# A change to a kernel

A Trainium2 kernel in raw Bass. Each change is traced through the code before it is run; then its result is given, and at the end why.

## The inputs

From the reference program:

~~~python
D_MODEL = 1024
BATCH = 1
SEQ = 1024
DEPTH = 1
MEM_LEN = 256
EXPAND = 2
D_MIX = EXPAND * D_MODEL
GLA_HEADS = 4
GLA_HEAD_K = 128
GLA_HEAD_V = 256
GLA_KEY_WIDTH = GLA_HEADS * GLA_HEAD_K
GLA_VAL_WIDTH = GLA_HEADS * GLA_HEAD_V
GLA_LOWRANK = 16
GLA_GATE_TAU = 16.0
HGRN_HEADS = 4
HGRN_HEAD_DIM = 128
HGRN_WIDTH = HGRN_HEADS * HGRN_HEAD_DIM
LB_FLOOR = 1e-30
XATTN_HEADS = 4
XATTN_HEAD_DIM = 128
XATTN_WIDTH = XATTN_HEADS * XATTN_HEAD_DIM
SPLIT_SIZES = (GLA_KEY_WIDTH, GLA_KEY_WIDTH, GLA_VAL_WIDTH, GLA_LOWRANK,
               HGRN_WIDTH, HGRN_WIDTH, HGRN_WIDTH,
               XATTN_WIDTH,
               D_MIX)
D_IN_PROJ = 6160
CHUNK = 16
NORM_EPS = 1e-6
GRID_W = 64
CTX_LEN = 256
N_MIXERS = 2
N_CONV_LAYERS = (DEPTH + N_MIXERS - 1) // N_MIXERS
N_DELTA_LAYERS = DEPTH // N_MIXERS
CONV_WIDTH = 31
DN_HEADS = 8
DN_HEAD_DIM = D_MODEL // DN_HEADS
DN_SHORT_CONV = 5
DN_CHUNK = 64
N_DIRS = 2
DN_QKV = 3 * D_MODEL
FFN_HIDDEN = 4 * D_MODEL
EPS = 1e-6
def setup_inputs(seed=0):
    out = dict(first_inputs(seed))
    for name, value in second_inputs(seed + 1).items():
        if name != "x":
            out[name + "_2"] = value
    return out
def setup_inputs(seed=0):
    import zlib
    import numpy as np
    out = dict(_drawn_inputs(seed))
    spreads = {}
    factors = {'gla_b_gate': 3.319,
     'norm1_g_2': 8.0,
     'norm2_g_2': 17.492,
     'final_g_2': 19.491,
     'conv_b_pw1_2': 8.0,
     'conv_b_dw_2': 8.0,
     'conv_ln_g_2': 23.051,
     'conv_ln_b_2': 23.63,
     'conv_b_pw2_2': 40.894}
    for name, (base, spread) in spreads.items():
        noise = np.random.default_rng([zlib.crc32(name.encode()), seed]).standard_normal(out[name].shape)
        drawn = base * np.exp(spread * noise) if base else spread * noise
        out[name] = __import__('jax').numpy.asarray(drawn.astype(out[name].dtype))
    for name, factor in factors.items():
        out[name] = (out[name] * factor).astype(out[name].dtype)
    return out
~~~

## The kernel

This version passes the check below. Parts that the changes do not touch are left out, as marked.

~~~python
from collections import Counter
from contextlib import ExitStack
import numpy as np
import concourse.bass as bass
from concourse import mybir
F32 = mybir.dt.float32
F32R = mybir.dt.float32r
U8 = mybir.dt.uint8
ALU = mybir.AluOpType
ACT = mybir.ActivationFunctionType
AXX = mybir.AxisListType.X
T = 1024
# ... lines 13 to 19 left out
NSEG = T // SEG
TAPS = 31
PAD = TAPS // 2
SEGP = SEG + 2 * PAD
NG = 4
GT = 4
HG = 8
NH = 2 * GT
NW = 4
# ... lines 29 to 35 stand in the diff
                "w2_out": 0.75},
        "pool": {"ptap": 1.45, "split": 2.5}}
AHEAD = 2.5
# ... lines 39 to 42 left out
VECS = [("norm_w", 8), ("b_gate", 4), ("gla_nw", 2), ("lb", 4), ("hgrn_nw", 1), ("mem_nw", 8), ("x_nw", 1),
        ("fin_w", 8), ("c", 8), ("b_mod", 48), ("n1", 8), ("n2", 8), ("fin_g", 8), ("b_pw1", 16),
        ("w_dw", 8 * TAPS), ("b_dw", 8), ("ln_g", 8), ("ln_b", 8), ("b_pw2", 8)]
# ... lines 46 to 50 left out
def unit_plan():
    plan = [("glr",)]
    for h in range(4):
        plan += [("gq", h), ("gk", h), ("gv", h, 0), ("gv", h, 1)]
        if h == 0:
            plan += [("mk", i) for i in range(4)] + [("mv", i) for i in range(4)]
    for p in range(2):
        for h in (2 * p, 2 * p + 1):
            plan += [("hq", h), ("hf", h)]
# ... lines 60 to 68 stand in the diff
    mlp = [[], []]
    for h in range(2):
        mlp[h] += [("w1", i, h) for i in range(GT)]
        for g in range(AHEAD_GROUPS):
            if g + 1 < AHEAD_GROUPS:
                mlp[h] += [("w1", (g + 1) * GT + i, h) for i in range(GT)]
            elif h:
                mlp[h] += [("w1", (g + 1) * GT + i, 2) for i in range(GT)]
            mlp[h] += [("w2", g, j, h) for j in range(4)]
    plan += [("pw2", f, 0) for f in range(8)] + mlp[0][:-4]
    plan += [("pw2", f, 1) for f in range(8)] + mlp[0][-4:] + mlp[1]
    for g in range(AHEAD_GROUPS, HG):
        if g + 1 < HG:
            plan += [("w1", (g + 1) * GT + i, 2) for i in range(GT)]
        plan += [("w2", g, j, 2) for j in range(4)]
    return plan
# ... lines 85 to 91 stand in the diff
        self.items, self.n = items, 0
class Plan:
    def __init__(self):
        self.order, self.nth, self.kinds = [], {}, Counter()
        self.use, self.uses, self.ended = {}, Counter(), {}
        self.square, self.before_conv, self.after_conv = {}, {}, set()
        self.now = {"pe": 0.0, "dve": 0.0, "pool": 0.0}
    def piece(self, kind, *a):
        for eng in ("dve", "pool"):
            if kind in COST[eng]:
                self.now[eng] = max(self.now[eng], 0 if kind in ("tap", "ptap") else self.now["pe"]) + COST[eng][kind]
        self.kinds[kind] += 1
        self.nth[(kind,) + a] = self.kinds[kind]
        self.order.append((kind,) + a)
    def take(self, ring, *name):
        bank = ring.items[ring.n % len(ring.items)]
        ring.n += 1
        self.uses[bank] += 1
        self.use[name] = (bank, self.uses[bank])
def make_plan():
    P = Plan()
    piece, take = P.piece, P.take
    G, S, O = Ring([0, 1, 2]), Ring([3, 4]), Ring([6, 7])
    n_units = len(UNITS)
    loaded, split, ended = [4], [0], P.ended
    at_unit = [0]
    now = P.now
    lanes = {"dve": [], "pool": []}
    hi_by, ahead = ["act"], [AHEAD]
    def u_split():
# ... lines 122 to 128 stand in the diff
        loaded[0] += 1
    def u_advance(j):
        while loaded[0] < min(n_units, j + NW) and loaded[0] - NW in ended:
            u_load()
# ... lines 133 to 138 stand in the diff
        u_advance(j)
        return j
    def u_done(j, *name):
        ended[j] = name
        u_advance(at_unit[0] - 1)
    bg, bg2 = [], []
    credit, rate, turn = [0.0], [0.5], [0]
    def tick(us):
        credit[0] += rate[0] * us
        while credit[0] >= 1.0 and (bg or bg2):
            credit[0] -= 1.0
            step()
        if not (bg or bg2):
            credit[0] = min(credit[0], 1.0)
        now["pe"] += us
        for lane in lanes:
            while lanes[lane] and now[lane] < now["pe"] + ahead[0]:
                lane_step(lane)
    def lane_add(lane, work):
        if not lanes[lane]:
            now[lane] = max(now[lane], now["pe"])
        lanes[lane].append(work)
    def lane_step(lane):
        try:
            next(lanes[lane][0])
        except StopIteration:
            lanes[lane].pop(0)
    def lanes_step():
        lane_step(min((x for x in lanes if lanes[x]), key=lambda x: now[x]))
# ... lines 168 to 175 left out
    def drain(upto=0):
        while len(bg) > upto:
            step()
        while bg2 and not upto:
            step_in(bg2)
# ... lines 181 to 189 left out
    def project(kind, out, n, before=None):
# ... lines 191 to 207 left out
    hi_by[0] = "pool"
# ... lines 209 to 212 left out
        for _ in range(4):
# ... lines 214 to 260 left out
    S = Ring([3, 4, 5])
# ... lines 262 to 265 left out
        for _ in range(LATER[0]):
            yield
        piece("scale", n, hh)
        for _ in range(LATER[1]):
# ... lines 270 to 359 left out
    for h in range(4):
        if h:
            project(("gq", h), "q_out", h, lambda: drain(1))
# ... lines 363 to 377 left out
    for p in range(2):
        for i in range(2):
            n = 4 + 2 * p + i
            project(("hq", n - 4), "q_out", n, lambda: drain(1 if i == 0 else 0))
# ... lines 382 to 387 left out
    for h in range(4):
        project(("xq", h), "q_out", 8 + h, lambda: drain(1))
# ... lines 390 to 393 left out
    def oi_load(e):
# ... lines 395 to 431 left out
        if (which, h) not in sq["last"]:
# ... lines 433 to 477 left out
    drain()
# ... lines 479 to 485 left out
    B = Ring([0, 1, 2, 3, 4, 5])
    ring[0] = B
    S = O
# ... lines 489 to 498 left out
        for _ in range(WAIT[0] + h):
# ... lines 500 to 504 left out
        for _ in range(WAIT[1]):
# ... lines 506 to 524 left out
    drain()
    P.before_conv = {b: max((n for n in P.use if P.use[n][0] == b), key=lambda n: P.use[n][1]) for b in (4, 5)}
    B = Ring([0, 1, 2, 3])
# ... lines 528 to 550 left out
    def together(kinds, names):
        js = [u_get(*kind) for kind in kinds]
        for name in names:
            take(B, *name)
# ... lines 555 to 557 left out
    def own_norm(h):
        piece("r1_dg", h)
        for _ in range(8):
            yield
        take(S, "r1_row", h)
        piece("r1_row", h)
        for _ in range(3):
            yield
        for f in range(8):
            piece("pre", f, h)
            yield
    def means(h):
        take(S, "mean", h)
        left = list(range(8))
        while left:
            ready = [f for f in left if (f, h) in co_done and (now["pe"] > co_done[f, h] + LATE or len(co_done) == 8 + 8 * h)]
            if ready:
                f = min(ready, key=lambda f: co_done[f, h])
                left.remove(f)
                piece("mean", f, h, len(left))
                now["pe"] += 4 * PASS
            yield
    def normed(h):
        take(S, "ysum", h)
# ... lines 582 to 603 stand in the diff
            if f:
                piece("z_lo", h, f - 1)
            yield
        piece("z_lo", h, 7)
    def conv_norm(h):
        yield from means(h)
        yield from normed(h)
    hi_by[0] = "act"
    bg.append(between_blocks(1))
# ... lines 613 to 615 left out
    for h in range(2):
        for f in range(8):
            while not up_free[(8 * h + f) % 10]:
                lanes_step()
            up_free[(8 * h + f) % 10] = False
            if f == 0 and h == 0:
                names = [("pa", 0, 0), ("pg", 0, 0)]
                together(names, names)
            else:
# ... lines 625 to 641 stand in the diff
            for _ in range(taps.get(n, 0)):
                if lanes["dve"]:
                    lane_step("dve")
# ... lines 645 to 652 stand in the diff
        def done(f):
            piece("pw2", f, h)
# ... lines 655 to 660 left out
        for f in range(2, 8):
            if f == 7:
                ahead[0] = 0.0
            product("pw2", f, h)
            done(f)
        ahead[0] = AHEAD
    def before_mlp(h):
# ... lines 668 to 670 left out
        for _ in range(WAIT[2]):
# ... lines 672 to 709 left out
    while not all((f, 1) in co_done for f in range(8)):
        lanes_step()
    drain()
    B = Ring([0, 1, 2, 3, 4, 5])
# ... lines 714 to 716 left out
    drain()
# ... lines 718 to 722 left out
    def last_norm(h):
        for _ in range(WAIT[0] + h):
# ... lines 725 to 728 left out
        for _ in range(WAIT[2]):
# ... lines 730 to 732 left out
        for k in range(8):
            piece("final", h, k)
    for g in range(AHEAD_GROUPS, HG):
# ... lines 736 to 740 left out
        else:
            sq["last"] = {}
            out_pair("w2", "w2_out", g, 0, (4,))
            out_halves("w2", "w2_out", g, (4,), lambda: bg.append(last_norm(0)))
            drain()
            bg.append(last_norm(1))
            drain()
# ... lines 748 to 750 left out
class Signals(dict):
# ... lines 752 to 756 left out
class Waits:
    def __init__(self, eng):
        self.eng, self.seen = eng, {}
    def wait_ge(self, sem, count):
# ... lines 761 to 767 stand in the diff
        base = [16512]
        END = 229344
        def at(name, cols, dt, off):
            assert off + cols * size[dt] <= END, (name, off + cols * size[dt] - END)
            return nc.alloc_sbuf_tensor_at(name, [128, cols], dt, offset=off)
        def take(name, cols, dt=F32):
            o = base[0]
            base[0] += (cols * size[dt] + 31) // 32 * 32
            return at(name, cols, dt, o)
        P = make_plan()
        nth, use, ended = P.nth, P.use, P.ended
        sig = Signals(nc, es)
        BANKS = [es.enter_context(nc.psum_tensor(f"B{i}", [128, 512], F32))[:, :] for i in range(8)]
        full = [sig[f"full{i}"] for i in range(8)]
        taken = [sig[f"taken{i}"] for i in range(8)]
        K4 = 4096
        hb0 = base[0]
        HB = take("HB", 2 * 8 * T, F32R)
        WH = take("WH", NW * 1024, F32R)
        wl0 = base[0]
        WL = take("WL", NW * 1024, F32R)
        RAW = at("RAW", NW * 1024, F32, wl0)
# ... lines 790 to 797 left out
        x0 = base[0]
# ... lines 799 to 846 left out
        MV = at("MV", 1024, F32, o + 5 * K4)
        PP = at("PP", 768, F32, o + 6 * K4)
        PT = at("PT", 512, F32, o + 6 * K4 + 3072)
        sets = [[at(f"set{i}{n}", 1024, F32, res0 + (3 * i + a) * K4) for a, n in enumerate("qkg")] for i in range(2)]
        TB = at("TB", 1024, F32, res0 + 6 * K4)
        AB = at("AB", 1024, F32, res0 + 7 * K4)
# ... lines 853 to 856 left out
        def decay(n, l, hh):
            if l == 0:
                return half(sets[n % 2][2], hh)
            o = 512 * hh + sum(256 >> i for i in range(l - 1))
            return TB[:, o:o + (256 >> (l - 1))]
        xo = x0 + K4
        GA = [at(f"GA{i}", 1024, F32, xo + i * K4) for i in range(2)]
        OI = [at(f"OI{i}", 1024, F32, xo + (2 + i) * K4) for i in range(2)]
        MX = [(at(f"MXH{i}", 1024, F32R, xo + (4 + 2 * i) * K4), at(f"MXL{i}", 1024, F32R, xo + (5 + 2 * i) * K4))
              for i in range(NM_)]
        MACC = [at(f"MACC{i}", 512, F32, xo + 14 * K4 + i * 2048) for i in range(2)]
        MRAW = at("MODRAW", 1536, F32, xo + 14 * K4 + 4096)
        ACC = {1: at("ACC1", 1024, F32, xo + 2 * K4), 2: at("ACC2", 1024, F32, xo + 3 * K4)}
        SQ = {1: [at(f"SQP{i}", 512, F32, xo + i * 2048) for i in range(4)]}
        SQ[2] = SQ[1]
        DG = at("DG", 1024, F32, xo + 14 * K4)
        TM = [at(f"TM{i}", 512, F32, xo + 6 * K4 + i * 2048) for i in range(4)]
        UPW = NSEG // 2 * SEGP
# ... lines 875 to 891 stand in the diff
            return ACC[3][:, :] if which == 3 else cut(ACC[which], h)
        def seg(b):
# ... lines 894 to 896 left out
        def tap(f, h, k):
            return seg(up_of(f, h)[:, :])[:, :, k:k + SEG]
        def wcol(f, k):
            return vcol("w_dw", f * TAPS + k)
        FIN = [at(f"FIN{i}", 1024, F32, hb0 + i * K4) for i in range(8)]
        SQ[4] = [at(f"SQ4{i}", 512, F32, hb0 + i * 2048) for i in range(4)]
# ... lines 903 to 908 stand in the diff
        for p in P.order:
            if p[0] == "turn_o":
# ... lines 911 to 914 left out
        fin_n = {p[1:]: i for i, p in enumerate(p for p in P.order if p[0] == "rms")}
        def wait_full(w, *name):
            b, i = use[name]
            w.wait_ge(full[b], i)
        def wait_taken(w, *name):
            b, i = use[name]
# ... lines 921 to 927 stand in the diff
        def wait_x_done(w):
            w.wait_ge(sig["x_lo"], 8)
            w.wait_ge(sig["x_add0"], 3)
            w.wait_ge(sig["x_add1"], 3)
        def pe_program(pe):
            w = Waits(pe)
            def start(name, first=True):
# ... lines 935 to 937 left out
                if name in P.after_conv:
# ... lines 939 to 948 stand in the diff
                        w.wait_ge(sig["x_lo"], k + 1)
                    else:
                        w.wait_ge(sig[f"x_hi{k % 2}"], k // 2 + 1)
                else:
                    kind = {1: ("m1_hi", "m1_lo"), 2: ("z_hi", "z_lo"), 3: ("m2_hi", "m2_lo")}[gen][part]
                    w.wait_ge(sig[kind], nth[kind, h, k])
            def proj(j, k, nk, names):
# ... lines 956 to 958 left out
                for n, (a, part) in enumerate(((hi, 0), (hi, 1), (lo, 0))):
# ... lines 960 to 1086 left out
            def turn_o(n, hh, f):
# ... lines 1088 to 1129 left out
            def wo(j, k, nk, names, g, f):
# ... lines 1131 to 1177 left out
            def r1_row(h):
# ... lines 1179 to 1185 left out
            def ysum(f, h):
# ... lines 1187 to 1191 left out
                i.then_inc(done if f == 7 else sig["ysum"], 1)
            def ln_row(h):
                row(("ln_row", h), LNDG[h][:, :], "ln_r")
            work = dict(proj=proj, x_sum=x_sum, x_row=x_row, m_sum=m_sum, m_row=m_row, mk=mk, mv=mv, values=values,
# ... lines 1196 to 1200 left out
            for kind, *a in P.order:
                if kind in work:
                    work[kind](*a)
# ... lines 1204 to 1211 left out
        def wait_product(w, h):
            wait_full(w, "pg", 7, h)
        def wait_conv_over(w):
            w.wait_ge(sig["taps_end"], P.kinds["taps_end"])
            w.wait_ge(sig["ptap"], P.kinds["ptap"])
        def wait_mixers_done(w):
            wait_full(w, "turn_o", 11, 1, 0)
# ... lines 1219 to 1223 left out
        def set_free(w, n):
            if n < 2:
                wait_x_done(w)
            elif n < 10:
                wait_full(w, "o", n - 2, 7)
            else:
                wait_full(w, "x_score", n - 2, 7)
# ... lines 1231 to 1242 stand in the diff
        def wait_own_norm(w, f, h):
            w.wait_ge(sig["pre"], nth["pre", f, h])
        osq_n = {p[1:]: i + 1 for i, p in enumerate(p for p in P.order if p[0] in ("chunk", "x_value"))}
        added = {}
        for p in P.order:
            if p[0] == "sq_add":
                added.setdefault((p[1], p[3]), []).append(p[1:])
        pool_taps = [p[1:] for p in P.order if p[0] == "ptap"]
        def square_ready(w, which, f, h):
            if which < 3:
                wait_taken(w, "wo_out", 3, f, h)
                w.wait_ge(sig["mix_m"], nth["mix", 15, 1])
# ... lines 1255 to 1265 stand in the diff
                wait_taken(w, "w2_out", HG - 1, f, h)
        def act_program(ac):
# ... lines 1268 to 1270 left out
            def x_hi_lo(k):
                if k % 2 == 0:
                    w.wait_ge(sig[f"d_x{k}"], 16)
# ... lines 1274 to 1280 stand in the diff
            def x_square(k):
                w.wait_ge(sig[f"d_x{k}"], 16)
# ... lines 1283 to 1365 left out
            def chunk(n, c):
# ... lines 1367 to 1370 left out
                if n:
                    wait_full(w, "turn_o", n - 1, c // 4, 1 if n <= 4 else 0)
                copy(OSB[:, c * dv:(c + 1) * dv], BANKS[b][:, 0:dv]).then_inc(taken[b], 1)
                squares_of(n, c, dv)
            def turn_o(n, hh, f):
                b, i = use["turn_o", n, hh, f]
                m = ot_n[n, hh, f]
                wait_full(w, "turn_o", n, hh, f)
# ... lines 1379 to 1391 left out
            def x_value(n, t):
# ... lines 1393 to 1395 left out
                wait_full(w, "turn_o", n - 1, t // 4, 0)
# ... lines 1397 to 1414 left out
            def sq(which, f, h):
# ... lines 1416 to 1420 left out
                ac.activation(SQ[which][i][:, :], rh(f, h), ACT.Square, **kw).then_inc(sig["sq"], 1)
# ... lines 1422 to 1430 left out
            def m2_hi(h, k):
# ... lines 1432 to 1437 left out
                ac.activation(hb(0, k, h), TN[h][k % 2][:, :], ACT.Identity,
                              bias=modcol[:, 24 + k:25 + k]).then_inc(sig["m2_hi"], 1)
            def glu(f, h):
                b, i = use["pg", f, h]
                n = 8 * h + f
                wait_full(w, "pg", f, h)
# ... lines 1444 to 1448 left out
            def pre(f, h):
                if f == 7:
                    wait_taken(w, "r1_row", h)
                else:
                    w.wait_ge(sig["pre_x"], nth["pre", f, h] - h)
                w.wait_ge(sig["gbv"], 1)
# ... lines 1455 to 1461 stand in the diff
                    wait_out_product(w)
                ac.activation(seg(CO[h][f][:, :]), tap(f, h, 0), ACT.Identity, scale=wcol(f, 0),
                              bias=vcol("b_dw", f)).then_inc(sig["ptap0"], 1)
            def ptap(f, h, k):
                n = pool_taps.index((f, h, k))
                if n >= 2:
                    w.wait_ge(sig["ptap"], n - 1)
                ac.activation(seg(PR[n % 2][:, :]), tap(f, h, k), ACT.Copy, scale=wcol(f, k)).then_inc(sig["ptap_act"], 1)
            def ysq(f, h):
                if f == 7:
                    wait_taken(w, "mean", h)
# ... lines 1473 to 1479 stand in the diff
                    w.wait_ge(sig["ysum"], nth["ysum", f - 4, h] - h)
                ac.activation(YT[h][f % 4][:, :], CO[h][f][:, :], ACT.Square).then_inc(sig["ysq"], 1)
            def z_hi(h, f):
                c = CO[h][f][:, :]
                if f == 7:
                    wait_taken(w, "ln_row", h)
                else:
# ... lines 1487 to 1496 stand in the diff
                n = nth["hid", i, h]
# ... lines 1498 to 1503 left out
                if h:
# ... lines 1505 to 1511 stand in the diff
            work = dict(x_hi_lo=x_hi_lo, split=split, x_square=x_square, x_row=x_row, m_square=m_square, m_row=m_row,
                        mk_out=mk_out, mv_out=mv_out, gate_up=gate_up, gate_log=gate_log, gate_exp=gate_exp, v_out=v_out,
                        bounds=bounds, forget=forget, turn_k=turn_k, chunk=chunk, turn_o=turn_o, x_score=x_score,
                        x_turn=x_turn, x_value=x_value, silu_c=silu_c, mix=mix, sq_first=sq_first, sq=sq, m1_hi=m1_hi,
                        m2_hi=m2_hi, glu=glu, pre=pre, ptap0=ptap0, ptap=ptap, ysq=ysq, z_hi=z_hi, hid=hid)
            w.wait_ge(sig["d_vec"], 16)
            w.wait_ge(sig["d_ident"], 16)
            for kind, *a in P.order:
                if kind in work:
                    work[kind](*a)
        def dve_program(dv):
# ... lines 1523 to 1734 left out
            def sq_add(which, f, h):
# ... lines 1736 to 1741 left out
                tt(acc, acc, SQ[which][i][:, :], ALU.add).then_inc(sig["sq_add"], 1)
# ... lines 1743 to 1778 left out
            def m1_lo(h, k):
                w.wait_ge(sig["m1_hi"], nth["m1_hi", h, k])
                stt(hb(1, k, h), TM[(8 * h + k) % 4][:, :], modcol[:, k:k + 1], hb(0, k, h).bitcast(F32), ALU.add,
# ... lines 1782 to 1791 stand in the diff
                times_row(TN[h][k % 2][:, :], k, h, A2[:, k:k + 1], "n3_row", 8 * h + k, "m2_mul")
            def m2_lo(h, k):
                w.wait_ge(sig["m2_hi"], nth["m2_hi", h, k])
                stt(hb(1, k, h), TN[h][k % 2][:, :], modcol[:, 24 + k:25 + k], hb(0, k, h).bitcast(F32), ALU.add,
                    ALU.subtract).then_inc(sig["m2_lo"], 1)
            def glu(f, h):
                b, i = use["pa", f, h]
                n = 8 * h + f
                wait_full(w, "pa", f, h)
                wait_taken(w, "pg", f, h)
# ... lines 1802 to 1807 left out
            def tap_(f, h, k):
                n = nth["tap", f, h, k]
                acc, src = sums[k % 2], tap(f, h, k)
                if k == 0:
                    up_ready(w, f, h)
                if k < 2:
                    if n <= 2:
                        wait_taken(w, *P.before_conv[4 + k])
                    elif k == 0:
                        w.wait_ge(sig["tap"], n - 1)
                    else:
                        w.wait_ge(sig["taps_end"], nth["taps_end", f, h] - 1)
                    if k == 0:
                        i = ts(acc, src, wcol(f, 0), vcol("b_dw", f), ALU.mult, ALU.add)
# ... lines 1822 to 1834 stand in the diff
                i.then_inc(sig["tap"], 1)
            def taps_end(f, h):
                co = CO[h][f][:, :]
                w.wait_ge(sig["tap"], nth["tap", f, h, TAPS - 1])
                tt(co, co, BANKS[5], ALU.add).then_inc(sig["taps_end"], 1)
            def r1_dg(h):
                w.wait_ge(sig["n1_pow"], 2 * h + 1)
                wait_out_product(w)
                if h:
                    wait_full(w, "r1_row", 0)
                tt(*spread_of(DGR[:, :], hs(R1, h), 4), ALU.mult).then_inc(sig["r1_dg"], 1)
            def pre(f, h):
                b, i = use["r1_row", h]
                wait_full(w, "r1_row", h)
# ... lines 1849 to 1860 left out
            def ln_r(h):
                b, i = use["ysum", h]
# ... lines 1863 to 1869 stand in the diff
                tt(*spread_of(LNDG[h][:, :], hs(RV, h), 4), ALU.mult).then_inc(sig["ln_r"], 1)
            def z_mul(h, f):
                b, i = use["ln_row", h]
                c = CO[h][f][:, :]
                wait_full(w, "ln_row", h)
                w.wait_ge(sig["ysq"], nth["ysq", f, h])
# ... lines 1876 to 1883 stand in the diff
                tt(GBV, modcol[:, 16:24], vcols("b_pw2", 8), ALU.mult).then_inc(sig["gbv"], 1)
            def a2():
# ... lines 1886 to 1894 left out
                stt(rh(f, h), BANKS[b], modcol[:, 16 + f:17 + f], rh(f, h), ALU.mult, ALU.add).then_inc(taken[b], 1)
            def n3_sum(h):
# ... lines 1897 to 1906 stand in the diff
                n = nth["hid", i, h]
                w.wait_ge(sig["hid_relu"], n)
# ... lines 1909 to 1928 left out
            def final(h, k):
# ... lines 1930 to 1932 left out
                stt(rh(k, h), rh(k, h), vcol("fin_g", k), BANKS[b], ALU.mult,
                    ALU.mult).then_inc(taken[b] if k == 7 else sig["final"], 1)
            work = dict(x_hi_lo=x_hi_lo, x_square=x_square, mask=mask, x_sum=x_sum, x_diag=x_diag, m_square=m_square,
# ... lines 1936 to 1939 left out
                        m1_lo=m1_lo, m2_mul=m2_mul, m2_lo=m2_lo, glu=glu, tap=tap_, taps_end=taps_end,
                        r1_dg=r1_dg, pre=pre, ysub=ysub, ln_r=ln_r, z_mul=z_mul, z_lo=z_lo, gbv=gbv, a2=a2, pw2=pw2, n3_sum=n3_sum, n3_row=n3_row, hid=hid,
                        w2_out=w2_out, n4_sum=n4_sum, n4_row=n4_row, final=final)
            w.wait_ge(sig["d_vec"], 16)
            w.wait_ge(sig["d_ident"], 16)
            for kind, *a in P.order:
                if kind in work:
                    work[kind](*a)
        def pool_program(po):
# ... lines 1949 to 1957 left out
            def x_square(k):
                if k % 2 and k > 1:
                    w.wait_ge(sig["x_sq"], k + 1)
                    if k > 3:
                        w.wait_ge(sig["x_add1"], k // 2 - 1)
# ... lines 1963 to 1974 stand in the diff
                root(xr_r, "x_pow")
# ... lines 1976 to 1998 left out
            def ptap(f, h, k):
                n = pool_taps.index((f, h, k))
# ... lines 2001 to 2007 left out
            def ln_r(h):
                wait_taken(w, "ysum", h)
# ... lines 2010 to 2016 left out
            work = dict(x_hi_lo=x_hi_lo, x_square=x_square, split=split, x_sum=x_sum, m_sum=m_sum, rms=rms, mix=mix,
# ... lines 2018 to 2021 left out
            for kind, *a in P.order:
                if kind in work:
                    work[kind](*a)
        def sp_program(sp):
            w = Waits(sp)
            def load_x(k):
                sp.dma_start(xr[k], xT[:, k, :]).then_inc(sig[f"d_x{k}"], 16)
# ... lines 2029 to 2035 stand in the diff
                wait_taken(w, "turn_o", n, hh, f)
                sp.dma_start(oscr[e, :, hh * 512:(hh + 1) * 512], OT[m % 4][:, :]).then_inc(sig[f"d_ot{m % 4}"], 16)
            def oi_load(e):
# ... lines 2039 to 2043 left out
                sp.dma_start(OI[e % 2][:, :], oscr[e, :, :]).then_inc(sig[f"d_oi{e % 2}"], 16)
            def mod_load(i):
# ... lines 2046 to 2049 left out
                sp.dma_start(MRAW[:, i % 3 * 512:i % 3 * 512 + 512], wmod[i, :, :]).then_inc(sig[f"d_mod{i % 3}"], 16)
            def res_load(f):
                wait_mixers_done(w)
                load_x(f)
            def final(h, k):
                if k == 7:
                    wait_taken(w, "n4_row", h)
# ... lines 2057 to 2063 stand in the diff
            load(0)
            load_x(1)
            load_x(2)
            load(1)
            for k in range(3, 8):
                load_x(k)
            sp.dma_start(mraw[:, :], memT).then_inc(sig["d_mem"], 16)
            load(2)
            sp.dma_start(mst[:, :], masks_d).then_inc(sig["d_mask"], 16)
            sp.dma_start(gupt[0:16, :], gup).then_inc(sig["d_gup"], 16)
            load(3)
            for kind, *a in P.order:
                if kind in work:
                    work[kind](*a)
# ... lines 2078 to 2080 left out
        def _(eng):
            pe_program(eng)
        @block.scalar
        def _(eng):
            act_program(eng)
        @block.vector
        def _(eng):
            dve_program(eng)
        @block.gpsimd
        def _(eng):
            pool_program(eng)
        @block.sync
        def _(eng):
            sp_program(eng)
def lay_out(inputs):
# ... lines 2096 to 2100 left out
    at = 0
# ... lines 2102 to 2107 left out
    wall = np.zeros((len(WALL), 128, 1024), np.float32)
# ... lines 2109 to 2117 left out
        elif n in ("gv", "hi"):
            t = cols(w_in, OFF[n] + u[1] * 256, 256, 4 * u[2], 4)
        elif n in OFF:
# ... lines 2121 to 2133 left out
        wall[i].reshape(t.shape)[...] = t
    wm = f["w_mod_2"][0]
    wmod = np.ascontiguousarray(wm.reshape(8, 128, 12, 512).transpose(2, 0, 1, 3)).reshape(96, 128, 512)
    def col(a):
        return a.reshape(-1, 128).T
    dw = f["conv_w_dw_2"][0].T.reshape(8, 128, TAPS).transpose(1, 0, 2).reshape(128, 8 * TAPS)
    parts = {"norm_w": f["norm_w"], "b_gate": f["gla_b_gate"], "gla_nw": f["gla_norm_w"], "lb": f["hgrn_lower_bounds"],
# ... lines 2141 to 2144 left out
    vecs = np.concatenate([dw if n == "w_dw" else col(parts[n]) for n, _ in VECS], axis=1)
    xT = f["x"][0].T.reshape(8, 128, T).transpose(1, 0, 2)
    memT = f["mem"][0].T.reshape(8, 128, 256).transpose(1, 0, 2).reshape(128, 2048)
# ... lines 2148 to 2154 left out
    arrays = {"wall": wall, "wmod": wmod, "xT": xT, "memT": memT, "vecs": vecs, "gup": f["gla_w_gate_up"][0],
              "ident": ident, "masks": masks}
    return {n: np.ascontiguousarray(a) for n, a in arrays.items()}
def kernel(**inputs):
    import concourse.bacc as bacc
    from concourse.bass_utils import run_bass_kernel_spmd
    nc = bacc.Bacc("TRN2", target_bir_lowering=False, num_devices=1)
    arrays = lay_out(inputs)
# ... lines 2163 to 2168 stand in the diff
~~~

## The check

Each version is built for the chip and then run in the instruction-level simulator with its race detector on. The run must end, and the outputs must be finite and agree with the reference within bounds. A version can fail by a data race, a semaphore race, a deadlock, NaN or inf, wrong values, a read of memory that it has not written, or a refusal by the build. The simulator fills memory that was never written with NaN and refuses most reads of bytes that still belong to an earlier tile.

## Change 1, to the kernel above

~~~diff
--- before.py
+++ after.py
@@ -29,7 +29,7 @@
 NM_ = 5
 RATE = [0.9, 1.1, 2.5, 2.2, 0.85]
 WAIT = [4, 11, 3]
-BY_POOL = (1, 5)
+BY_POOL = ((1, 3, 5), (1, 5))
 AHEAD_GROUPS = 4
 COST = {"dve": {"glu": 0.75, "tap": 0.69, "taps_end": 0.7, "ysub": 0.7, "ln_r": 0.8, "z_mul": 0.7, "z_lo": 0.7, "pre": 0.75,
                 "pw2": 0.75, "sq_add": 0.7, "m1_mul": 0.75, "m1_lo": 0.75, "m2_mul": 0.75, "m2_lo": 0.75, "hid": 1.4,
@@ -60,9 +60,13 @@
         plan += [("hi", p, 0), ("hi", p, 1)]
     plan += [("xq", h) for h in range(4)]
     plan += [("gate", e) for e in range(5)]
+    ahead = [("ahead", kind, f) for f in range(8) for kind in ("pa", "pg")]
     for g in range(NG):
-        plan += [("wo", g, j) for j in range(4)]
-        plan += [("gate", e) for e in range(4 * g + 5, min(4 * g + 9, 16))]
+        for u in [("wo", g, j) for j in range(4)] + [("gate", e) for e in range(4 * g + 5, min(4 * g + 9, 16))]:
+            plan.append(u)
+            if g < NG - 1 and ahead:
+                plan.append(ahead.pop(0))
+    assert not ahead
     for h in range(2):
         for f in range(8):
             plan += [("pa", f, h), ("pg", f, h)]
@@ -85,7 +89,12 @@
 UNITS = unit_plan()
 BY_TOKENS = ("pa", "pg", "pw2", "w1", "w2")
 def contents(unit):
-    return unit[:-1] if unit[0] in BY_TOKENS else unit
+    return unit[1:] if unit[0] == "ahead" else unit[:-1] if unit[0] in BY_TOKENS else unit
+def is_ahead(unit):
+    return unit[0] == "ahead"
+def is_split(unit):
+    return unit[0] in ("pa", "pg")
+AHEAD_UNITS = [u[1:] for u in UNITS if is_ahead(u)]
 WALL = list(dict.fromkeys(contents(u) for u in UNITS))
 class Ring:
     def __init__(self, items):
@@ -122,7 +131,8 @@
         q = split[0]
         while loaded[0] <= q:
             u_load()
-        piece("split", q, hi_by[0])
+        if not is_split(UNITS[q]):
+            piece("split", q, hi_by[0])
         split[0] += 1
     def u_load():
         piece("load", loaded[0])
@@ -133,6 +143,12 @@
         while split[0] < min(n_units, j + 3, loaded[0]):
             u_split()
     def u_get(*kind):
+        while is_ahead(UNITS[at_unit[0]]):
+            j = at_unit[0]
+            at_unit[0] += 1
+            u_advance(j)
+            piece("put_back", j)
+            ended[j] = ("put_back",)
         j = at_unit[0]
         assert UNITS[j] == kind, (UNITS[j], kind)
         at_unit[0] += 1
@@ -582,22 +598,17 @@
         for f in range(8):
             piece("ysub", f, h)
             piece("ysq", f, h)
-            if f:
-                piece("ysum", f - 1, h)
-            yield
-        if h == 0:
-            take(B, "r1_row", 0)
-            piece("r1_row", 0)
-            for f in range(8):
-                piece("pre", f, 0)
-        piece("ysum", 7, h)
-        yield
+            if f >= 3:
+                piece("ysum", f - 3, h)
+            yield
+        for f in range(5, 8):
+            piece("ysum", f, h)
+            yield
         piece("ln_r", h)
-        yield
-        yield
+        for _ in range(5):
+            yield
         take(S, "ln_row", h)
         piece("ln_row", h)
-        yield
         for f in range(8):
             piece("z_mul", h, f)
             piece("z_hi", h, f)
@@ -625,17 +636,18 @@
                 product("pa", f, h)
                 product("pg", f, h)
             piece("glu", f, h)
-            if f in BY_POOL:
+            if f in BY_POOL[h]:
                 lane_add("pool", conv_pool(f, h))
             else:
                 lane_add("dve", conv_dve(f, h))
             if f == 1 and not h:
                 drain()
                 piece("pads", 1)
-                piece("r1_dg", 0)
+            if f == 4 and not h:
+                drain()
+                bg.append(own_norm(0))
         if not h:
-            drain()
-            bg.append(means(0))
+            bg.append(conv_norm(0))
     def beside(work, taps):
         for n, _ in enumerate(work):
             now["pe"] = max(now["pe"], now["dve"])
@@ -645,8 +657,8 @@
     while not all((f, 0) in co_done for f in range(8)):
         lanes_step()
     while bg:
+        now["pe"] = max(now["pe"], now["dve"])
         step_in(bg)
-    beside(normed(0), {9: 2, 10: 1})
     sq["n"] = 0
     sq["last"] = {}
     def second_product(h):
@@ -761,7 +773,7 @@
         if self.seen.get(id(sem), 0) < count:
             self.eng.wait_ge(sem, count)
             self.seen[id(sem)] = count
-def build_program(nc, wall, wmod, xT, memT, vecs, gup, ident_d, masks_d, out, oscr):
+def build_program(nc, wall, wmod, xT, memT, vecs, gup, ident_d, masks_d, out, oscr, parts):
     es = ExitStack()
     with es:
         size = {F32: 4, F32R: 4, U8: 1}
@@ -875,17 +887,18 @@
         K2 = 2048
         SG = [at(f"SG{i}", 512, F32, x0 + i * K2) for i in range(2)]
         CO = [[at(f"CO{f}", 512, F32, x0 + (2 + f) * K2) for f in range(8)],
-              [at(f"COB{f}", 512, F32, hb0 + (8 + f) * K4 + K2) for f in range(8)]]
-        YT = [[at(f"YT{h}{i}", 512, F32, x0 + (10, 18)[h] * K2 + i * K2) for i in range(4)] for h in range(2)]
-        LNDG = [at(f"LNDG{h}", 512, F32, x0 + (14, 22)[h] * K2) for h in range(2)]
+              [at(f"COB{f}", 512, F32, x0 + 18 * K2 + (8 + f) % 10 * UPW * 4 if f not in BY_POOL[1] else
+                  x0 + 21 * K2 + 10 * UPW * 4 if f == BY_POOL[1][0] else hb0 + (8 + f) * K4 + K2) for f in range(8)]]
+        YT = [[at(f"YT{h}{i}", 512, F32, (x0 + (10 + i) * K2, hb0 + (4 + i) * K4 + K2)[h]) for i in range(4)] for h in range(2)]
+        LNDG = [at(f"LNDG{h}", 512, F32, (x0 + 14 * K2, hb0 + 3 * K4 + K2)[h]) for h in range(2)]
         RL = at("RL", 512, F32, x0 + 16 * K2)
         ACC[3] = at("ACC3", 512, F32, x0 + 17 * K2)
         UP = [at(f"UP{i}", UPW, F32, x0 + 18 * K2 + i * UPW * 4) for i in range(10)]
         PR = [at(f"PR{i}", 512, F32, x0 + 18 * K2 + 10 * UPW * 4 + i * K2) for i in range(2)]
         DGR = at("DGR", 512, F32, x0 + 20 * K2 + 10 * UPW * 4)
-        SQ[3] = [at(f"SQ3{h}{i}", 512, F32, (hb0 + (2 + i) * K4 + K2, x0 + (23 + i) * K2)[h]) for h in range(2) for i in range(2)]
-        TN = [[at(f"TN{h}{i}", 512, F32, (hb0 + i * K4 + K2, x0 + (25 + i) * K2)[h]) for i in range(2)] for h in range(2)]
-        DG3 = [at(f"DG3{h}", 512, F32, (hb0 + 4 * K4 + K2, x0 + 27 * K2)[h]) for h in range(2)]
+        SQ[3] = [at(f"SQ3{h}{i}", 512, F32, x0 + ((12, 23)[h] + i) * K2) for h in range(2) for i in range(2)]
+        TN = [[at(f"TN{h}{i}", 512, F32, x0 + ((10, 25)[h] + i) * K2) for i in range(2)] for h in range(2)]
+        DG3 = [at(f"DG3{h}", 512, F32, x0 + (14, 27)[h] * K2) for h in range(2)]
         HID = [[[at(f"HID{'HL'[part]}{i}{h}", 512, F32R, x0 + (h * 18 + 2 * i + part) * K2) for h in range(2)]
                 for part in range(2)] for i in range(NH)]
         def acc_of(which, h):
@@ -903,6 +916,13 @@
         ACC[4], DG4 = FIN[2], FIN[3]
         def slot(q):
             return slice(q % NW * 1024, q % NW * 1024 + 1024)
+        raw_n, parts_n, at_slot = {}, {}, Counter()
+        for q, u in enumerate(UNITS):
+            kind = "parts" if is_split(u) else "raw"
+            at_slot[kind, q % NW] += 1
+            (parts_n if is_split(u) else raw_n)[q] = at_slot[kind, q % NW]
+        back_n = {q: 1 + sum(is_ahead(UNITS[p]) for p in range(q % NW, q, NW)) for q, u in enumerate(UNITS) if is_ahead(u)}
+        back_of = {u[1:]: q for q, u in enumerate(UNITS) if is_ahead(u)}
         def generation(j):
             return {"pa": 1, "pg": 1, "pw2": 2, "w1": 3}.get(UNITS[j][0], 0)
         ot_n = {}
@@ -921,7 +941,9 @@
             w.wait_ge(taken[b], i)
         def wait_unit_read(w, q):
             name = ended[q]
-            if name[0] == "mv_end" and name[1] < 3:
+            if is_ahead(UNITS[q]):
+                w.wait_ge(sig[f"d_back{q % NW}"], 32 * back_n[q])
+            elif name[0] == "mv_end" and name[1] < 3:
                 w.wait_ge(sig["mv_unit"], name[1] + 1)
             else:
                 wait_full(w, *(("mv_out", 1) if name[0] == "mv_end" else name))
@@ -939,10 +961,16 @@
                     w.wait_ge(sig["taps_end"], P.kinds["taps_end"])
                 return BANKS[b], full[b]
             def weights(j):
-                w.wait_ge(sig[f"w_hi{j % NW}"], j // NW + 1)
+                if is_split(UNITS[j]):
+                    w.wait_ge(sig[f"d_hi{j % NW}"], 16 * parts_n[j])
+                else:
+                    w.wait_ge(sig[f"w_hi{j % NW}"], raw_n[j])
                 return WH[:, slot(j)], WL[:, slot(j)]
             def wait_low(j):
-                w.wait_ge(sig[f"w_lo{j % NW}"], j // NW + 1)
+                if is_split(UNITS[j]):
+                    w.wait_ge(sig[f"d_lo{j % NW}"], 16 * parts_n[j])
+                else:
+                    w.wait_ge(sig[f"w_lo{j % NW}"], raw_n[j])
             def wait_hb(gen, part, k, h):
                 if gen == 0:
                     if part:
@@ -1231,12 +1259,12 @@
         def up_ready(w, f, h):
             wait_taken(w, "pa", f, h)
         def last_tap(w, f, h):
-            if f in BY_POOL:
+            if f in BY_POOL[h]:
                 w.wait_ge(sig["ptap_act"], nth["ptap", f, h, TAPS - 1])
             else:
                 w.wait_ge(sig["tap"], nth["tap", f, h, TAPS - 1])
         def conv_done(w, f, h):
-            if f in BY_POOL:
+            if f in BY_POOL[h]:
                 w.wait_ge(sig["ptap"], nth["ptap", f, h, TAPS - 1])
             else:
                 w.wait_ge(sig["taps_end"], nth["taps_end", f, h])
@@ -1255,11 +1283,9 @@
                 w.wait_ge(sig["mix_lo"], nth["mix", 15, 1])
             elif which == 3:
                 w.wait_ge(sig["m1_lo"], 16)
+                w.wait_ge(sig["z_lo"], 8 * h + 8)
                 if h:
-                    wait_conv_over(w)
                     wait_full(w, "n3_sum", 0)
-                else:
-                    wait_product(w, 1)
                 wait_taken(w, "pw2", f, h)
             else:
                 wait_full(w, "hid", 4 * HG - 1, 1)
@@ -1274,7 +1300,7 @@
                     copy(hb(0, k), xr[k], scale=vcol("norm_w", k)).then_inc(sig["x_hi0"], 1)
             def split(q, by):
                 if by == "act":
-                    w.wait_ge(sig[f"d_raw{q % NW}"], 16 * (q // NW + 1))
+                    w.wait_ge(sig[f"d_raw{q % NW}"], 16 * raw_n[q])
                     if q >= NW:
                         wait_unit_read(w, q - NW)
                     copy(WH[:, slot(q)], RAW[:, slot(q)]).then_inc(sig[f"w_hi{q % NW}"], 1)
@@ -1455,7 +1481,7 @@
                 ac.activation(rh(f, h), rh(f, h), ACT.Identity, bias=GBV[:, f:f + 1]).then_inc(sig["pre"], 1)
             def ptap0(f, h):
                 up_ready(w, f, h)
-                if h:
+                if h and f != BY_POOL[1][0]:
                     wait_product(w, 1)
                 else:
                     wait_sums(w)
@@ -1473,7 +1499,7 @@
                 else:
                     w.wait_ge(sig["ysub"], nth["ysub", f, h] - h)
                 if h:
-                    wait_conv_over(w)
+                    wait_product(w, 1)
                 else:
                     wait_out_product(w)
                 if f >= 4:
@@ -1487,10 +1513,9 @@
                     w.wait_ge(sig["z_mul"], nth["z_mul", h, f] - h)
                 ac.activation(c, c, ACT.Silu, scale=vcol("ln_g", f), bias=vcol("ln_b", f)).then_inc(sig["z_silu"], 1)
                 w.wait_ge(sig["z_silu"], nth["z_hi", h, f])
+                wait_product(w, h)
                 if h:
-                    w.wait_ge(sig["m2_lo"], 8)
-                else:
-                    wait_product(w, 0)
+                    wait_full(w, "ln_row", 1)
                 copy(hb(0, f, h), c).then_inc(sig["z_hi"], 1)
             def hid(i, h):
                 b, u = use["hid", i, h]
@@ -1505,7 +1530,7 @@
                     w.wait_ge(sig["m2_lo"], 16)
                 else:
                     up_ready(w, 7, 1)
-                    w.wait_ge(sig["z_lo"], 8)
+                    w.wait_ge(sig["m2_lo"], 8)
                 if i >= NH:
                     wait_full(w, "w2_out", i // GT - 2, 7, h)
                 copy(HID[i % NH][0][h][:, :], BANKS[b]).then_inc(sig["hid_hi"], 1)
@@ -1782,10 +1807,7 @@
                     ALU.subtract).then_inc(sig["m1_lo"], 1)
             def m2_mul(h, k):
                 w.wait_ge(sig["a2"], 2)
-                if h:
-                    wait_conv_over(w)
-                else:
-                    wait_product(w, 1)
+                w.wait_ge(sig["z_lo"], 8 * h + 8)
                 if k >= 2:
                     w.wait_ge(sig["m2_lo"], 8 * h + k - 1)
                 wait_taken(w, "pw2", k, h)
@@ -1822,13 +1844,11 @@
                     else:
                         i = ts(acc, src, wcol(f, 1), None, ALU.mult)
                 else:
-                    w.wait_ge(sig["tap"], n - 2)
+                    w.wait_ge(sig["tap"], n - 1 if h and k == TAPS - 1 else n - 2)
                     out_ = acc
                     if k == TAPS - 1:
                         out_ = seg(CO[h][f][:, :])
-                        if h:
-                            wait_product(w, 1)
-                        else:
+                        if h == 0:
                             wait_sums(w)
                             wait_out_product(w)
                     i = stt(out_, src, wcol(f, k), acc, ALU.mult, ALU.add)
@@ -1863,7 +1883,7 @@
                 wait_full(w, "ysum", h)
                 ts(hs(RV, h), BANKS[b][:, 0:4], 1.0 / D, EPS, ALU.mult, ALU.add).then_inc(taken[b], 1)
                 if h:
-                    wait_conv_over(w)
+                    wait_product(w, 1)
                 else:
                     wait_out_product(w)
                 w.wait_ge(sig["ln_pow"], h + 1)
@@ -1876,8 +1896,7 @@
                 tt(c, c, BANKS[b], ALU.mult).then_inc(taken[b] if f == 7 else sig["z_mul"], 1)
             def z_lo(h, f):
                 w.wait_ge(sig["z_hi"], nth["z_hi", h, f])
-                if h == 0:
-                    wait_product(w, 0)
+                wait_product(w, h)
                 tt(hb(1, f, h), CO[h][f][:, :], hb(0, f, h).bitcast(F32), ALU.subtract).then_inc(sig["z_lo"], 1)
             def gbv():
                 wait_mod(w, 4, 5)
@@ -1897,10 +1916,7 @@
                 mean_plus_eps(hs(R3, h), ("n3_sum", h), slice(4 * h, 4 * h + 4), D)
             def n3_row(h):
                 w.wait_ge(sig["n3_pow"], h + 1)
-                if h:
-                    wait_conv_over(w)
-                else:
-                    wait_product(w, 1)
+                w.wait_ge(sig["z_lo"], 8 * h + 8)
                 tt(*spread_of(DG3[h][:, :], hs(R3, h), 4), ALU.mult).then_inc(sig["n3_row"], 1)
             def hid(i, h):
                 b, u = use["hid", i, h]
@@ -1963,12 +1979,12 @@
                     po.tensor_tensor(acc01[1][:, :], acc01[1][:, :], xsq[2 + k // 2 % 2][:, :], ALU.add).then_inc(sig["x_add1"], 1)
             def split(q, by):
                 raw, hi, lo = RAW[:, slot(q)], WH[:, slot(q)], WL[:, slot(q)]
-                w.wait_ge(sig[f"d_raw{q % NW}"], 16 * (q // NW + 1))
+                w.wait_ge(sig[f"d_raw{q % NW}"], 16 * raw_n[q])
                 if q >= NW:
                     wait_unit_read(w, q - NW)
                 if by == "pool":
                     po.tensor_scalar(hi, raw, 1.0, 0.0, ALU.mult, ALU.add).then_inc(sig[f"w_hi{q % NW}"], 1)
-                w.wait_ge(sig[f"w_hi{q % NW}"], q // NW + 1)
+                w.wait_ge(sig[f"w_hi{q % NW}"], raw_n[q])
                 po.tensor_tensor(lo, raw, hi.bitcast(F32), ALU.subtract).then_inc(sig[f"w_lo{q % NW}"], 1)
             def x_sum():
                 wait_taken(w, "x_sum")
@@ -2029,7 +2045,21 @@
             def load(q):
                 if q >= NW:
                     wait_unit_read(w, q - NW)
-                sp.dma_start(RAW[:, slot(q)], wall[WALL.index(contents(UNITS[q])), :, :]).then_inc(sig[f"d_raw{q % NW}"], 16)
+                if is_split(UNITS[q]):
+                    of = contents(UNITS[q])
+                    back = back_of[of]
+                    w.wait_ge(sig[f"d_back{back % NW}"], 32 * back_n[back])
+                    n = AHEAD_UNITS.index(of)
+                    sp.dma_start(WH[:, slot(q)].bitcast(F32), parts[n, 0, :, :]).then_inc(sig[f"d_hi{q % NW}"], 16)
+                    sp.dma_start(WL[:, slot(q)].bitcast(F32), parts[n, 1, :, :]).then_inc(sig[f"d_lo{q % NW}"], 16)
+                else:
+                    sp.dma_start(RAW[:, slot(q)], wall[WALL.index(contents(UNITS[q])), :, :]).then_inc(sig[f"d_raw{q % NW}"], 16)
+            def put_back(q):
+                n = AHEAD_UNITS.index(contents(UNITS[q]))
+                w.wait_ge(sig[f"w_hi{q % NW}"], raw_n[q])
+                sp.dma_start(parts[n, 0, :, :], WH[:, slot(q)].bitcast(F32)).then_inc(sig[f"d_back{q % NW}"], 16)
+                w.wait_ge(sig[f"w_lo{q % NW}"], raw_n[q])
+                sp.dma_start(parts[n, 1, :, :], WL[:, slot(q)].bitcast(F32)).then_inc(sig[f"d_back{q % NW}"], 16)
             def turn_o(n, hh, f):
                 m = ot_n[n, hh, f]
                 e = 2 * n + f if n < 4 else 4 + n
@@ -2057,7 +2087,7 @@
                 else:
                     w.wait_ge(sig["final"], 7 * h + k + 1)
                 sp.dma_start(out[k * 128:(k + 1) * 128, h * 512:(h + 1) * 512], rh(k, h)).then_inc(sig["d_out"], 16)
-            work = dict(load=load, turn_o=turn_o, oi_load=oi_load, mod_load=mod_load, res_load=res_load, final=final)
+            work = dict(load=load, put_back=put_back, turn_o=turn_o, oi_load=oi_load, mod_load=mod_load, res_load=res_load, final=final)
             sp.dma_start(ident[:, :], ident_d).then_inc(sig["d_ident"], 16)
             sp.dma_start(vec[:, :], vecs).then_inc(sig["d_vec"], 16)
             load_x(0)
@@ -2163,6 +2193,7 @@
     aps = [nc.dram_tensor(n, a.shape, mybir.dt.from_np(a.dtype), kind="ExternalInput").ap() for n, a in arrays.items()]
     out = nc.dram_tensor("outT", (D, T), F32, kind="ExternalOutput").ap()
     oscr = nc.dram_tensor("oscr", (16, 128, T), F32, kind="Internal").ap()
-    build_program(nc, *aps, out, oscr)
+    parts = nc.dram_tensor("parts", (len(AHEAD_UNITS), 2, 128, 1024), F32, kind="Internal").ap()
+    build_program(nc, *aps, out, oscr, parts)
     r = run_bass_kernel_spmd(nc, [arrays], core_ids=[0])
     return np.ascontiguousarray(r.results[0]["outT"].T)[None]
~~~

### Trace

1. Hunks in order.
 - `BY_POOL` becomes per half: f 1, 3, 5 for h=0 and f 1, 5 for h=1.
 - `unit_plan` interleaves 16 `("ahead", kind, f)` units among `wo`/`gate`. `contents`, `is_ahead`, `is_split` and `AHEAD_UNITS` follow.
 - `u_split` emits nothing for `pa`/`pg`. `u_get` walks over ahead units and emits `put_back`.
 - `normed` is reordered. `r1_row`/`pre` of h=0 move into `own_norm(0)`, and `conv_norm(0)` goes in the background.
 - `CO[1]`, `YT[1]`, `LNDG[1]`, `SQ[3][0]`, `TN[0]`, `DG3[0]` move, and their waits change.
 - `raw_n`, `parts_n`, `back_n`, `back_of`; semaphores `d_hi`, `d_lo`, `d_back` per slot; DRAM tensor `parts` [16, 2, 128, 1024].
 - The last tap of h=1 waits `n - 1`.

2. Ahead units. g=0 holds 4 `wo` and gates 5..8, so 8 places; g=1 holds 8 more. The 16 entries are used up there and `assert not ahead` holds. No two ahead units are adjacent. `contents(("ahead","pa",3))` is `("pa",3)`, and so is `contents(("pa",3,1))`, so `WALL` has one row for both and `back_of` finds its key.

3. Can `put_back(j)` precede `split(j)` in the order? `u_get` calls `u_advance(j)` first, which splits while `split[0] < min(n_units, j + 3, loaded[0])`. Unit j was loaded once j-4 ended; with an ordinary unit j-1 finished before the next get, that has happened. The SP wait on `w_hi`/`w_lo` then names earlier pieces. `ended[j]` is set after the piece, so the load of j+4, which waits on `d_back`, comes later on the SP queue. No cycle arises here.

4. Counts. Each put-back adds 16 twice to `d_back{slot}`, and readers wait `32 * back_n`. For the first ahead unit in a slot, `back_n`=1 and the wait is 32, reached only by both full DMAs. The next put-back in that slot follows, on SP, the load that already waited 32, so no later increment can stand in. The Trainium skill's DMA page warns about two in-flight DMAs sharing a semaphore; an intermediate value is never waited for here. `d_raw`, `w_hi`, `w_lo` now count raw units only (`raw_n`), and `d_hi`/`d_lo` count `parts_n`; every slot's numbers run 1, 2, 3 without gaps.

5. Bytes of a slot. `RAW` aliases `WL`. The load at q waits `wait_unit_read(q - NW)`: for an ahead unit both put-backs, otherwise the PE's last read. A `pa` load writes `WH` and `WL` directly; it also waits for `d_back` of its own unit, so `parts` is written before it is read. DRAM and SBUF sides are both viewed as F32, so no cast occurs on the SP queue. The bits fed to F32R matmuls were written through F32R outputs by the split. Whether a builder check objects to the DMA as producer, the Trainium skill does not say.

6. `CO[1][f]` for f outside (1, 5) is `UP[(8+f)%10]`, the source of its own taps. f=0 gives UP8, f=2 UP0, f=7 UP5. Is the final tap safe in place? With `SEGP = SEG + 2 * PAD`, PAD=15, element (s,i) is read at s·SEGP+30+i and written at s·SEG+i, always lower. Elements not yet read lie at higher addresses still. The `stt` has two tensor inputs, so the split-half 2-port order of the Vector page does not apply. Tap 29 also reads this buffer; `n - 1 if h and k == TAPS - 1` closes it. No h=2 reuses the slot.

7. The pool ones. `CO[1][1]` sits directly after `DGR`, with `wait_sums` and `wait_out_product` before its first write. `HID` for h=1 ends at x0+34·2048=69632, below it if SEG is 64 (UPW 752, start 73088). Its end is x0+75136; x0 is in left-out lines, so the total against `END` cannot be formed. `CO[1][5]` stays in the low half-1 part of HB; `wait_product(w, 1)` guards it, and `z_lo(1,5)` is elementwise.

8. `YT[1]` takes the high parts of features 4..7, half 1, and `LNDG[1]` feature 3. Writers `ysq` and `ln_r` now wait `wait_product(w, 1)`, so the pa/pg reads of half 1 are over. Does `z_hi(1, 3..7)` overwrite them too soon? It waits `wait_full(w, "ln_row", 1)`; that row reads `LNDG[1]` and depends on the finished `ysum`, hence on all YT reads. Closed.

9. `TN[0]`, `SQ[3][0]`, `DG3[0]` land on x0 + 10..14 K2, that is on `YT[0]` and `LNDG[0]`. Their writers wait `z_lo >= 8`, which follows z_mul, ln_row and ysum of half 0. For half 1 the buffers at 23..27 K2 overlie UP and so CO[1]; the wait is `z_lo >= 16`, after the last CO read. Removing `wait_conv_over` there loses nothing, since every column must be convolved before its z.

10. `HID` half 0 covers 0..15 K2, over CO[0], TN[0], SQ, DG3. `hid` now waits `m2_lo >= 8`, itself behind `z_lo` 8, the squares' sum and n3_row; `up_ready(w, 7, 1)` keeps SG safe. Half 1 waits `m2_lo >= 16`. No early overwrite.

11. Order of `normed`: `ysq(4)` needs `ysum(0)`, emitted at f=3; `ysq(7)` needs `ysum(3)`, emitted at f=6. The remaining three follow. The YT ring of four cannot lock.

12. `own_norm(0)` runs after f=4 of half 0. `r1_row` now uses banks 6/7, released by the last `pre`. ACT's `pre` waits `gbv`; where that piece stands is left out, but `between_blocks(1)` is drained at f=1 and again all background work at f=4. It writes `rh(f,0)`, which no pa/pg product reads.

13. `conv_norm(0)` now overlaps half 1's products. `z_hi(0)` writes half 0 of HB behind `wait_product(w, 0)` while the PE reads half 1. `LNDG[0]` overlies `TM[0]`; `ln_r(0)` needs all eight convolutions of half 0, and f=5 on Pool ends near the end of half 1's loop, after `glu(0,1)`, whose product needed every m1_lo. Could `means(0)` spin while the plan is built, with `len(co_done)` already past 8? It then needs `now["pe"]` beyond `co_done + LATE`. Roughly, Pool's three columns at 30·1.45 µs end before 158 µs, and PE stands near 170 µs after sixteen pairs; the margin is on the right side.

14. Weighing. No traced access lacks an ordering line. The riskiest is the in-place last tap over UP, closed by the `n - 1` wait and the falling write address. What remains open is space at the end of x0, the F32R loads by DMA, and the place of `gbv`. The forecast is a pass.

Verdict before the run: it passes the check (chance of passing: 73 in 100).

### Result

The version passed the check.

## Why change 1 passed

A near version failed with a data race:

~~~text
RaceCondition: Single-core race (core 0)
WRITE(COB0_138) without proper synchronization with prior op READ(UP8_166) which is DVE instruction #1392, but this WRITE is only synchronized with DVE instructions through #1391.
[cut]
~~~

From that version to this one:

~~~diff
--- before.py
+++ after.py
@@ -1845,5 +1845,5 @@
                         i = ts(acc, src, wcol(f, 1), None, ALU.mult)
                 else:
-                    w.wait_ge(sig["tap"], n - 2)
+                    w.wait_ge(sig["tap"], n - 1 if h and k == TAPS - 1 else n - 2)
                     out_ = acc
                     if k == TAPS - 1:
~~~

The change places `CO[1][f]`, for f outside `BY_POOL[1]`, on `x0 + 18 * K2 + (8 + f) % 10 * UPW * 4`, the address of an `UP` buffer. For f=0 that is `UP8`, the column its own 31 taps read. Tap 30 therefore writes over bytes that tap 29 reads.

The line that keeps this right is `w.wait_ge(sig["tap"], n - 1 if h and k == TAPS - 1 else n - 2)`. The taps alternate between two accumulators, so `n - 2` covers the accumulator dependency but leaves tap 29 unordered. With `n - 1`, tap 29 must have completed. Tap 30's own read and write overlap safely in ascending order: it reads at s·SEGP+30+i and writes at s·SEG+i, always lower.

The near version differs only in that wait. Its message says `WRITE(COB0_138)` is unordered against `READ(UP8_166)`, DVE instruction #1392, being synchronized only through #1391. That is likely tap 29 against tap 30 of f=0.

The deciding rule comes from the message: on VectorE, program order alone is not accepted for a write after a read. Whether the near version goes wrong on a chip is not run; the Vector page measures read-after-write, not this order.

In the kernel before the change, `COB0` lay in `HB`, apart from `UP8`.

The trace in hindsight. Step 6 decided it: it found that `CO[1]` overlies the source of its own taps, named the tap 29 read, and closed it with `n - 1`. 

Step 13's "158 µs" and "170 µs" are estimates resting on left-out lines; the pass shows only that the plan gets built, not those times. Step 7's addresses are conditional on an unseen SEG.

The pass settles, for the build and simulator, the three doubts left open in step 14: space at the end of `x0`, F32R operands loaded by DMA, and the place of `gbv`.

To carry over. When an output buffer is moved onto the source buffer of the same accumulation, check that the final write waits for every earlier read of that source, including the instruction just before it on the same engine: a wait sized for alternating accumulators leaves that one out.
